# A change to a kernel

A Trainium2 kernel in raw Bass. Each change is traced through the code before it is run; then its result is given, and at the end why.

## The inputs

From the reference program:

~~~python
D_MODEL = 1024
BATCH = 1
SEQ = 256
DEPTH = 2
DEC_BATCH = 8
DEC_SEQ = 1
PAST_LEN = 2048
PAGE_SIZE = 128
GLA_HEADS = 4
GLA_DK = D_MODEL // 2 // GLA_HEADS
GLA_DV = D_MODEL // GLA_HEADS
GLA_RANK = 16
GLA_NORMALIZER = 16.0
GLA_CHUNK = 64
ATT_HEADS = 16
ATT_KV_HEADS = 4
ATT_DH = D_MODEL // ATT_HEADS
IDX_HEADS = 8
IDX_DH = 64
TOPK_MAX = 256
ATT_QBLK = 32
N_BUCKETS = 32
MAX_DISTANCE = 128
N_EXPERTS = 64
TOP_K = 8
N_GROUPS = 8
TOPK_GROUPS = 4
EXPERT_FF = 256
SHARED_FF = 256
ROUTE_SCALE = 2.5
MOE_BLK = 128
EPS = 1e-6
N_GLA_LAYERS = (DEPTH + 1) // 2
N_DSA_LAYERS = DEPTH // 2
kernel_name = 'gla_dsa_moe_hybrid_step'
~~~

## The kernel

This version passes the check below. Parts that the changes do not touch are left out, as marked.

~~~python
from contextlib import ExitStack
import math
import numpy as np
import concourse.bass as bass
from concourse import mybir
from concourse.bass import IndirectOffsetOnAxis, ds
F32 = mybir.dt.float32
BF16 = mybir.dt.bfloat16
I32 = mybir.dt.int32
U32 = mybir.dt.uint32
ALU = mybir.AluOpType
ACT = mybir.ActivationFunctionType
AX = mybir.AxisListType.X
P = 128
D = 1024
KT = D // P
SEQ, DEC = 256, 8
TOK = SEQ + DEC
TP = 3 * P
TT = 3
GH, GDK, GDV, CH = 4, 128, 256, 64
NE, TOPK, NG, TOPG, FF = 64, 8, 8, 4, 256
CAP = 64
# ... lines 24 to 27 left out
AH, KVH, DH, IH, IDH = 16, 4, 64, 8, 64
PAGE, NPG = 128, 16
PAST = PAGE * NPG
ROW = 4
WS = 4
THIRD = 2048
NEG = -1e30
GONE = -2e38
# ... lines 36 to 42 stand in the diff
    CONST[_name] = (_n, _w)
    _n += _w
NCONST = _n
def bucket(dist):
    dist = max(dist, 0)
# ... lines 48 to 50 left out
def distance_onehot():
    c = np.zeros((32, 384), np.float32)
    for y in range(384):
        c[bucket(255 - y), y] = 1
    return c
def constants():
    c = {k: np.zeros((P, w), np.float32) for k, (_, w) in CONST.items()}
# ... lines 58 to 65 stand in the diff
    c["valid"][:] = (np.arange(3)[None, :] * P + p) < TOK
    c["pcol"][:] = p
    c["jcol"][:] = (p >= CAP) + OOB
    c["iota"][:] = np.arange(NOV)[None, :]
    c["scanm"][:] = (np.arange(256) % CH != 0)[None, :]
# ... lines 71 to 84 left out
    return np.concatenate([c[k] for k in CONST], axis=1)
VROW = {"mix": 0, "ffn": 16, "final": 32, "gnorm": 40, "bg2": 42, "lng": 46, "lnb": 47}
def build(nc, ins, outs):
    ctx = ExitStack()
    with ctx:
        def sb(name, shape, dt=F32):
            return ctx.enter_context(nc.sbuf_tensor(name, shape, dt))
        sems = {}
        def S(name):
            if name not in sems:
                sems[name] = ctx.enter_context(nc.semaphore(name))
            return sems[name]
        class Chain:
            def __init__(self, eng, name):
                self.eng, self.sem, self.n, self.base = eng, S(name), 0, None
            def __call__(self, ins):
                ins.then_inc(self.sem, 1)
# ... lines 102 to 111 left out
        PS = ctx.enter_context(nc.psum_tensor("PS", [P, 8, 512], F32))
        cst = sb("cst", [P, NCONST])
        K = {k: cst[:, o:o + w] for k, (o, w) in CONST.items()}
        ring = sb("ring", [P, WS, 3, THIRD])
        xT = sb("xT", [P, KT, TOK])
        hT = sb("hT", [P, KT, TP])
        modT2 = sb("modT", [P, 2, 48, 9])
        modA = sb("modA", [P, KT, 9])
        cT = sb("cT", [P, KT, 32])
        vT = sb("vT", [P, 48])
        bT = sb("bT", [P, 96])
        rstd = sb("rstd", [P, TOK])
        mrow = sb("mrow", [P, 3 * 256])
# ... lines 125 to 131 stand in the diff
            at = [0]
            def take(*shape, dt=F32):
                n = int(np.prod(shape))
                words = n if dt != BF16 else (n + 1) // 2
                ap = arena[:, at[0]:at[0] + words]
# ... lines 137 to 149 left out
        dv = Chain(dve, "dve_chain")
        ac = Chain(act, "act_chain")
        def bank(i, n=512):
            return PS[:, i, 0:n]
        def bc(ap, axis, n):
            ap = ap.unsqueeze(axis)
            shape = list(ap.shape)
            shape[axis] = n
            return ap.broadcast_to(shape)
        class Ring:
            def __init__(self):
                self.next, self.loads, self.uses = 0, [0] * WS, [0] * WS
            def slot(self):
# ... lines 163 to 166 left out
        prior = {}
# ... lines 168 to 176 left out
        def load_item(item, thirds):
# ... lines 178 to 180 left out
            for t, src in enumerate(thirds):
                dst = ring[:, s, t, :]
                if len(src.shape) == 3:
                    dst = dst.rearrange("p (k n) -> p k n", n=src.shape[2])
                sp.dma_start(dst, src).then_inc(S(f"slot_loaded{s}"), 16)
# ... lines 186 to 209 left out
        hk, hv = GH * GDK, GH * GDV
        w_in = ins["gla_w_in"][0]
        w_dsa = ins["dsa_w_in"][0]
        tk = carver()
# ... lines 214 to 218 left out
        def sp_setup():
            sp.dma_start(cst[:], ins["consts"]).then_inc(S("setup_in"), 16)
            sp.dma_start(crow[0:1, :], ins["c_prompt"]).then_inc(S("setup_in"), 16)
            sp.dma_start(crow[1:9, :], ins["c_sample"]).then_inc(S("setup_in"), 16)
            for name, key, n in (("norm_mix", "mix", 16), ("norm_ffn", "ffn", 16)):
                r = VROW[key]
                sp.dma_start(vrow[r:r + n, :], ins[name].rearrange("l (k p) -> (l k) p", p=P)).then_inc(S("setup_in"), 16)
            sp.dma_start(vrow[32:40, :], ins["norm_final"].rearrange("(k p) -> k p", p=P)).then_inc(S("setup_in"), 16)
            sp.dma_start(vrow[40:42, :], ins["gla_gnorm"].rearrange("l (k p) -> (l k) p", p=P)).then_inc(S("setup_in"), 16)
            sp.dma_start(vrow[42:46, :], ins["gla_b_g2"].rearrange("l (k p) -> (l k) p", p=P)).then_inc(S("setup_in"), 16)
            for r, name in ((46, "dsa_idx_ln_g"), (47, "dsa_idx_ln_b")):
                for half in range(2):
                    sp.dma_start(vrow[r:r + 1, 64 * half:64 * half + 64], ins[name]).then_inc(S("setup_in"), 16)
            sp.dma_start(brow[0:96, :], ins["b_ada"].rearrange("l (k p) -> (l k) p", p=P)).then_inc(S("setup_in"), 16)
# ... lines 233 to 255 left out
        def dve_setup():
# ... lines 257 to 259 left out
            dve.tensor_copy(triB[:], K["tri"])
            dve.memset(onesB[:], 1.0)
            dve.tensor_copy(slotB[:], K["slot"])
# ... lines 263 to 266 left out
            for t in range(TT):
                n = P if t < 2 else DEC
                for half in range(2):
                    dve.wait_ge(S("setup_turned"), 2 * t + half + 2)
# ... lines 271 to 276 left out
        def pe_ada(l, items=range(8)):
# ... lines 278 to 280 left out
            for i in items:
                item = it_ada[l][i]
                s, _ = item
# ... lines 284 to 301 left out
        def act_ada(l, items=range(8)):
            if l and 0 in items:
                act.wait_ge(S("route_dve"), RD[0]["mask"] + 1)
            for i in items:
# ... lines 306 to 311 left out
                act.copy(mrow[:, 512:768], PS[:, 1, 0:256]).then_inc(S("mod_rows"), 1)
        def dve_ada(l, items=range(8)):
            for i in items:
                dve.wait_ge(S("mod_fold"), 8 * l + i + 1)
                dve.tensor_tensor(modT2[:, l, 6 * i:6 * i + 6, :],
                                  PS[:, 2, 0:96].rearrange("p (k c) -> p k c", c=16)[:, :, 0:9],
                                  bc(bT[:, 48 * l + 6 * i:48 * l + 6 * i + 6], 2, 9), ALU.add).then_inc(S("mod_T"), 1)
# ... lines 319 to 322 left out
        def act_norm(n, sqbuf, b):
            if n in (1, 3):
                for k in range(KT):
                    act.wait_ge(S("mix_added"), 8 * (n // 2) + k + 1)
                    act.activation(sqbuf[:, k, :], xT[:, k, :], ACT.Square).then_inc(S("x_sq"), 1)
            else:
                act.wait_ge(S("x_new"), n + 1)
                act.activation(sqbuf[:], xT[:], ACT.Square).then_inc(S("x_sq"), 1)
            act.wait_ge(S("x_ms"), n + 1)
            act.activation(rstd[:], PS[:, b, 0:TOK], ACT.Sqrt, bias=K["eps"]).then_inc(S("x_rms"), 1)
# ... lines 333 to 342 left out
        def dve_norm(n, l, part, b):
            modT = modT2[:, l]
            shift, scale = modT[:, 24 * part:24 * part + 8, :], modT[:, 24 * part + 8:24 * part + 16, :]
# ... lines 346 to 351 left out
            for k in range(KT):
                dve.tensor_scalar(hT[:, k, 0:SEQ], hT[:, k, 0:SEQ], modA[:, k, 0:1], shift[:, k, 0:1], ALU.mult, ALU.add)
            dv(dve.tensor_tensor(hT[:, :, SEQ:TOK], hT[:, :, SEQ:TOK], modA[:, :, 1:9], ALU.mult))
            dve.tensor_tensor(hT[:, :, SEQ:TOK], hT[:, :, SEQ:TOK], shift[:, :, 1:9], ALU.add).then_inc(S("h_ready"), 1)
        def add_gated(k, src, modT, g0, tmp):
            dve.scalar_tensor_tensor(out=xT[:, k, 0:SEQ], in0=src[:, 0:SEQ], scalar=modT[:, g0 + k, 0:1],
                                     in1=xT[:, k, 0:SEQ], op0=ALU.mult, op1=ALU.add)
            dv(dve.tensor_tensor(tmp, src[:, SEQ:TOK], modT[:, g0 + k, 1:9], ALU.mult))
# ... lines 360 to 388 stand in the diff
        def sp_gla():
            for i, item in enumerate(it_gla):
                load_item(item, [cols(w_in, 768 * i + 256 * t) for t in range(3)])
            for i, item in enumerate(it_gout):
                load_512(item, ins["gla_w_out"][0], 512 * i)
        def pe_gla():
            pe.wait_ge(S("h_ready"), 1)
            pe.wait_ge(S("small_in"), 64)
            for k in range(KT):
                m = pe.matmul(PS[0:16, 0, 0:TOK], wg1[:, k, :], hT[:, k, 0:TOK], start=(k == 0), stop=(k == KT - 1))
            m.then_inc(S("gla_pe"), 1)
            pe.wait_ge(S("gla_dve"), GD["g1_out"] + 1)
            for h in range(GH):
                m = pe.matmul(PS[:, 4 + h, 0:TOK], wg2[0:16, h * P:(h + 1) * P], g1T[0:16, :], start=True, stop=True)
            m.then_inc(S("gla_pe"), 1)
            for m_ in range(24):
# ... lines 405 to 495 stand in the diff
                if k % 4 == 0:
                    item_ready(pe, item)
                if k >= 4:
                    pe.wait_ge(S("mix_added"), 8 * n + k - 3)
                w3 = third(item[0], (k % 4) // 2)
                for kk in range(KT):
                    m = pe.matmul(PS[:, 4 + k % 4, 0:TOK], w3[:, kk, (k % 2) * P:(k % 2 + 1) * P], src[:, kk, :],
# ... lines 503 to 505 left out
                    pe_norm_tile(2 * n + 1, k - 2)
                if k % 4 == 3:
                    pe.wait_ge(S("mix_out"), 8 * n + k + 1)
                    pe.sem_inc(S(f"slot_used{item[0]}"), 1)
            for k in range(KT - 2, KT):
# ... lines 511 to 518 stand in the diff
                dve.wait_ge(S("mix_out"), 8 * n + k + 1)
                add_gated(k, PS[:, 4 + k % 4, :], modT2[:, n], 16, tmp)
                dve.sem_inc(S("mix_added"), 1)
            dve.sem_inc(S("x_new"), 1)
        def dve_gla():
            dve.wait_ge(S("bias_out"), 16)
            dve.wait_ge(S("gla_pe"), GP["g1"] + 1)
            dve.tensor_copy(g1T[0:16, :], PS[0:16, 0, 0:TOK]).then_inc(S("gla_dve"), 1)
            for m_ in range(16):
                dve.wait_ge(S("proj"), m_ + 1)
                src = PS[:, m_ % 4, 0:TOK]
                if m_ < 4:
                    ins_ = dve.tensor_scalar(pT[:, m_, :], src, GDK ** -0.5, None, ALU.mult)
                else:
                    ins_ = dve.tensor_copy(pT[:, m_, :], src)
                ins_.then_inc(S("proj_dve"), 1)
                if m_ == 5:
                    dve.wait_ge(S("softplus"), 1)
                    for h in range(GH):
                        dv(dve.tensor_tensor_scan(cL[:, h, :], K["scanm"], Lg[:, h, 0:SEQ], 0.0, ALU.mult, ALU.add))
# ... lines 539 to 600 stand in the diff
            act.wait_ge(S("gla_pe"), GP["z"] + 1)
            for h in range(GH):
                ins_ = act.activation(Lg[:, h, :], PS[:, 4 + h, 0:TOK], ACT.Exp, bias=nb[:, h:h + 1], scale=-1.0)
            ac(ins_)
            act.activation(Lg, Lg, ACT.Ln, bias=K["ones"][:, 0:1], scale=1.0).then_inc(S("softplus"), 1)
            act.wait_ge(S("softplus"), 1)
            act.activation(eg, Lg[:, :, SEQ:TOK], ACT.Exp, scale=-1 / 16)
# ... lines 608 to 640 stand in the diff
            for i in range(NS):
                pool.wait_ge(S(f"sstate_out{i}"), 16 * len(range(i, DEC, NS)))
        def store_state(b):
            pool.wait_ge(S("sstate"), b + 1)
            pool.dma_start(outs["gla_s"][0, b].rearrange("h d v -> d h v"), sbuf[b % NS]).then_inc(S(f"sstate_out{b % NS}"), 16)
        tk = carver()
# ... lines 647 to 652 left out
        tk.at[0] = 4096
# ... lines 654 to 656 left out
        tk.at[0] = 8192
# ... lines 658 to 669 left out
        Sel = [tk(TT, 7, P, dt=BF16) for _ in range(2)]
# ... lines 671 to 687 left out
        y_d = [nc.dram_tensor(f"y_rows{l}", (TOK * TOPK * 2, D // 2), F32, kind="Internal").ap() for l in range(2)]
# ... lines 689 to 704 left out
        def load_expert(s, e, l, sem):
            for t, src in enumerate(expert_w(l, e)):
                dst = ring[:, s, t, :]
                if t == 2:
                    dst = dst.rearrange("p (k n) -> p k n", k=2)
                sp.dma_start(dst, src).then_inc(sem, 16)
        def sp_router(l):
            if l:
                sp.wait_ge(S("mix_in"), 2)
            else:
                sp.wait_ge(S("mod_fold"), 8)
            sp.dma_start(wr, ins["moe_w_router"][l].rearrange("(k p) e -> p k e", p=P)).then_inc(S("route_w"), 16)
            sp.dma_start(rb, ins["moe_router_bias"][l:l + 1, :].broadcast_to([P, NE])).then_inc(S("route_w"), 16)
# ... lines 718 to 873 left out
        def pe_combine(l):
            pe.wait_ge(S("acc"), PER["acc"] * l + 1)
            pe.matmul(PS[:, 2, 0:TOPK], K["expand"][0:DEC, :], Wk[0:DEC, 2, :], start=True, stop=True).then_inc(S("acc_T"), 1)
            pe.wait_ge(S("acc"), PER["acc"] * l + 2)
            pe.transpose(PS[:, 3, 0:P], accS.rearrange("p c n -> p (c n)"), K["ident"]).then_inc(S("acc_T"), 1)
# ... lines 879 to 888 left out
        def dve_route(l):
# ... lines 890 to 902 left out
            dv(dve.tensor_tensor(c2, c2, bc(K["gtri"], 1, TT), ALU.mult))
# ... lines 904 to 954 left out
            dve.memset(gidx, 0)
            dv(dve.tensor_copy(MV[:, :, :, 2], Rall.rearrange("p t b -> p b t")))
            for i in range(7):
                if l == 1 and i == 3:
                    dve_shared(l)
# ... lines 960 to 966 stand in the diff
                    dve_ada(1, [i - 1])
            dve.wait_ge(S("sel_used"), PER["sel_used"] * l + 7)
            halves = [slice(CAP * b, CAP * b + CAP) for b in range(2)]
            pairs = lambda a: a.rearrange("p (m b) c -> p b m c", b=2)
# ... lines 971 to 993 left out
        def dve_experts(l):
            def body(i, n, h2, u, over):
# ... lines 996 to 1001 left out
                dve.tensor_copy(ysb[b], bank(6 + b)).then_inc(M(l, "ysb"), 1)
            main_and_overflow(dve, l, body, True)
        def dve_combine(l):
# ... lines 1005 to 1028 left out
            for T in range(2):
                if T:
                    dve.wait_ge(S("acc_T"), PER["acc_T"] * l + (T + 2))
                for half in range(2):
                    dve.wait_ge(S(f"y_in{half}"), PER["y_in0"] * l + 16 * (T + 1))
                    for r in range(4):
                        src, w = yb[half][:, r, :], Wk[:, T, 4 * half + r:4 * half + r + 1]
# ... lines 1036 to 1054 left out
        def act_route(l):
            act.wait_ge(S("route_pe"), PER["route_pe"] * l + RP[l]["logits"] + 1)
            act.activation(s_, PS[:, 0, 0:192].rearrange("p (t e) -> p t e", e=NE), ACT.Exp, scale=-1.0).then_inc(S("route_exp"), 1)
            for T in range(TT):
                n = P if T < 2 else DEC
                act.wait_ge(S("route_pe"), PER["route_pe"] * l + RP[l]["hrow_T"] + (T + 1))
                act.copy(hrow[0:n, T, :], PS[0:n, 1 + 2 * T:3 + 2 * T, :].rearrange("p b n -> p (b n)")).then_inc(S("hrow_sb"), 1)
# ... lines 1062 to 1064 left out
            act.activation(sgS, PS[:, 4:6, 0:TOK], ACT.Silu).then_inc(S("sh_silu"), 1)
# ... lines 1066 to 1083 left out
        def act_combine(l):
            act.wait_ge(S("all_scattered"), PER["all_scattered"] * l + 1)
            for k in range(TOPK):
                src = y_d[l].rearrange("(t k j) n -> t k (j n)", k=TOPK, j=2)[SEQ:TOK, k, :].rearrange("t (f n) -> t f n", n=64)
                act.dma_start(yS[:, k, :], src).then_inc(S("y_in2"), 16)
            for T in range(2):
                for half in range(2):
                    if T:
                        act.wait_ge(S("y_used"), PER["y_used"] * l + (2 * (T - 1) + half + 1))
                    src = y_d[l].rearrange("(t k j) n -> t k (j n)", k=TOPK, j=2)[T * P:(T + 1) * P, 4 * half:4 * half + 4, :]
# ... lines 1094 to 1120 left out
        bias_d = nc.dram_tensor("bias_rows", (AH, P, 384), F32, kind="Internal").ap()
# ... lines 1122 to 1142 left out
        tk = carver()
# ... lines 1144 to 1165 left out
        tk = carver()
        tk.at[0] = DSA0
# ... lines 1168 to 1194 left out
        def sp_dsa():
# ... lines 1196 to 1210 left out
            for h in range(0, AH, 4):
                src = bias_d[h:h + 4].rearrange("h p f -> h (p f)")[:, 127:127 + 383 * P].rearrange("h (p f) -> p h f", f=383)[:, :, 0:256]
# ... lines 1213 to 1235 left out
        def pe_dsa():
# ... lines 1237 to 1422 left out
            for jj in range(4):
                for b in range(DEC):
                    pe.wait_ge(S(vsem[b][0]), vsem[b][1] + 16 * (jj + 1))
                    for pg in range(4):
                        m = pe.matmul(sums(b), PT[:, jj * 4 + pg, AH * b:AH * (b + 1)], vraw[b][:, pg, :], start=False, stop=(jj == 3 and pg == 3),
                                      skip_group_check=True)
# ... lines 1429 to 1437 left out
        def dve_dsa():
# ... lines 1439 to 1471 left out
            for rnd in range(8):
                src = sc if rnd == 0 else sw
# ... lines 1474 to 1481 left out
            for it in range(8):
# ... lines 1483 to 1488 left out
                src = PS[:, 0:2, :].rearrange("p b (g n) -> p (b g) n", g=2)[:, :, 0:n]
# ... lines 1490 to 1508 left out
            for Pq in range(2):
                for r in range(2):
                    q = slice(64 * r, 64 * r + 64)
                    dst = Qs[q, Pq, :].rearrange("p (b x) -> p b x", x=144)[:, :, (2 * Pq + r) * 4:(2 * Pq + r) * 4 + 4]
# ... lines 1513 to 1516 left out
            dve.tensor_tensor(xi[0:DEC, :].rearrange("p (b h) -> p b h", h=IH), bc(w8[0:DEC, :], 1, DEC), bc(K["ident"][0:DEC, 0:DEC], 2, IH), ALU.mult)
# ... lines 1518 to 1586 left out
            for kv in range(KVH):
                for g in range(4):
                    q = slice(32 * g, 32 * g + AH)
                    dst = Osel[q, :].rearrange("p (b c d) -> p b c d", b=2, c=2)[:, :, 0]
                    src = PS[q, 1, :].rearrange("p (b k d) -> p k b d", b=2, k=KVH)[:, kv]
# ... lines 1592 to 1673 left out
        def sp_final():
            for T in range(TT):
                n = P if T < 2 else DEC
                sp.wait_ge(S("dsa_dve"), DVE_STEP[f"row{T}"])
                dst = outs["y_p"][0, T * P:(T + 1) * P, :] if T < 2 else outs["y_s"][:, 0, :]
# ... lines 1679 to 1682 left out
        def _(sp_):
# ... lines 1684 to 1702 left out
        def _(pe_):
# ... lines 1704 to 1719 left out
        def _(dve_):
# ... lines 1721 to 1742 left out
        def _(act_):
# ... lines 1744 to 1760 left out
        def _(pool_):
# ... lines 1762 to 1774 left out
def kernel(**inputs):
# ... lines 1776 to 1780 left out
    arrays, ins, outs = {}, {}, {}
    for name in _INS:
        a = _np.ascontiguousarray(inputs[name])
        arrays[f"in_{name}"] = a
        ins[name] = nc.dram_tensor(f"in_{name}", a.shape, _mybir.dt.from_np(a.dtype), kind="ExternalInput").ap()
    arrays["in_consts"] = constants()
    ins["consts"] = nc.dram_tensor("in_consts", (P, NCONST), F32, kind="ExternalInput").ap()
    arrays["in_onehot"] = distance_onehot()
    ins["onehot"] = nc.dram_tensor("in_onehot", (32, 384), F32, kind="ExternalInput").ap()
    for name, shape in _OUTS:
        outs[name] = nc.dram_tensor(f"out_{name}", shape, F32, kind="ExternalOutput").ap()
# ... lines 1792 to 1794 left out
~~~

## The check

Each version is built for the chip and then run in the instruction-level simulator with its race detector on. The run must end, and the outputs must be finite and agree with the reference within bounds. A version can fail by a data race, a semaphore race, a deadlock, NaN or inf, wrong values, a read of memory that it has not written, or a refusal by the build. The simulator fills memory that was never written with NaN and refuses most reads of bytes that still belong to an earlier tile.

## Change 1, to the kernel above

~~~diff
--- before.py
+++ after.py
@@ -36,7 +36,7 @@
 ROUTE_SCALE = 2.5
 CONST = {}
 _n = 0
-for _name, _w in (("ident", 128), ("tri", 128), ("gmask", 64), ("slot", 128), ("fold", 9), ("gtri", 64),
+for _name, _w in (("ident", 128), ("tri", 128), ("gmask", 128), ("slot", 64), ("fold", 9), ("gtri", 64),
                   ("valid", 3), ("pcol", 1), ("jcol", 1), ("iota", NOV), ("scanm", 256),
                   ("ohs", 129), ("expand", 128), ("hsum", 8), ("cau", 128), ("row", 1), ("kvsel", 4), ("ones", 1), ("ones1024", 128),
                   ("ones256", 128), ("blk64", 128), ("expt", 8), ("eps", 1)):
@@ -58,8 +58,8 @@
     p, f = np.arange(P)[:, None], np.arange(P)[None, :]
     c["ident"][:] = p == f
     c["tri"][:] = p < f
-    c["gmask"][:] = (p % CH) <= np.arange(CH)[None, :]
-    c["slot"][:] = f % CAP + 1
+    c["gmask"][:] = (p // CH == f // CH) & (p <= f)
+    c["slot"][:] = np.arange(CAP)[None, :] + 1
     c["fold"][:] = (p % 32) == np.arange(9)[None, :]
     g = np.arange(64)
     c["gtri"][:] = ((g % 8) < (g // 8))[None, :]
@@ -125,7 +125,7 @@
         shT = sb("shT", [P, KT, TOK])
         triB = sb("triB", [P, P], BF16)
         onesB = sb("onesB", [P, P], BF16)
-        slotB = sb("slotB", [P, P], BF16)
+        slotB = sb("slotB", [P, CAP], BF16)
         AW = 17088
         arena = sb("arena", [P, AW])
         def carver(width=AW):
@@ -360,29 +360,31 @@
             dv(dve.tensor_tensor(xT[:, k, SEQ:TOK], xT[:, k, SEQ:TOK], tmp, ALU.add))
         tk = carver()
         pT = tk(24, TOK)
-        qe, ke, qb, kd = (tk(GH, SEQ) for _ in range(4))
-        cL = tk(GH, SEQ)
-        dL = tk(GH, SEQ)
+        qe, ke, qb, cL, kd, dL = (tk(GH, SEQ) for _ in range(6))
         vtok = tk(2, hv)
         kdt = tk(2, hk)
-        attS = tk(2, GH, CH)
-        Sst = tk(GH, GDV)
+        attS = tk(2, GH, P)
+        vv = tk(2, GDV)
         eg = sb("eg", [P, GH, DEC])[:]
         oT = shT
-        wg1 = Sst.rearrange("p h v -> p (h v)")[:, TOK:TOK + P].rearrange("p (k n) -> p k n", k=KT)
-        wg2 = dL.rearrange("p h t -> p (h t)")[:, 0:hk]
-        g1T = Sst.rearrange("p h v -> p (h v)")[:, 0:TOK]
-        kdt0 = 6336 + 4 * 1024 + 2 * 1024 + 2048
-        Lg = arena[:, kdt0:kdt0 + GH * TOK].rearrange("p (h t) -> p h t", h=GH)
-        kmask = arena[:, 6336:6336 + DEC * hk].rearrange("p (b n) -> p b n", b=DEC)
-        osq = arena[:, 6336:6336 + KT * TOK].rearrange("p (k t) -> p k t", k=KT)
-        ktok8 = cL.rearrange("p h t -> p (h t)")[:, 0:hk]
-        vtok8 = dL.rearrange("p h t -> p (h t)")
-        NS = 5
-        sbuf = [arena[:, o:o + 1024].rearrange("p (h v) -> p h v", h=GH) for o in (8 * TOK, 8 * TOK + 1024, 4 * TOK)]
-        sbuf += [hT.rearrange("p k t -> p (k t)")[:, o:o + 1024].rearrange("p (h v) -> p h v", h=GH) for o in (0, 1024)]
-        GP = {'g1': 0, 'z': 1, 'v_T': 2, 'kd_T': 4, 'att': 6, 'kv8_T': 8, 'o_ms': 9}
-        GD = {'g1_out': 0, 'dL': 1, 'dE': 2, 'kd': 3, 'v_tok': 4, 'kd_tok': 6, 'att_out': 8, 'kmask': 10, 'o_all': 11}
+        flat = lambda a: a.rearrange("p a b -> p (a b)")
+        Sst = [flat(a).rearrange("p (h v) -> p h v", h=GH) for a in (ke, qe)]
+        kd0 = 6336 + 4 * 1024
+        kmask = arena[:, kd0:kd0 + 2048].rearrange("p (b j n) -> p b j n", b=DEC, j=2)
+        junk = flat(cL)[:, 0:GDV]
+        qm = rstd[:, 0:256].rearrange("p (h b c) -> p h b c", h=GH, c=DEC)
+        on = [hT.rearrange("p k t -> p (k t)")[:, D * T:D * T + (D if T < 2 else GDV)] for T in range(TT)]
+        oms, ors = modA[:, 0, :], modA[:, 1, :]
+        lg0 = kd0 + 2048 + 2048
+        Lg = arena[:, lg0:lg0 + GH * TOK].rearrange("p (h t) -> p h t", h=GH)
+        spare = arena[:, 16064:17088]
+        g1T = spare[:, 0:TOK]
+        wg1 = spare[:, TOK:TOK + P].rearrange("p (k n) -> p k n", k=KT)
+        wg2 = flat(dL)[:, 0:hk]
+        NS = 4
+        sbuf = [arena[:, o:o + 1024].rearrange("p (h v) -> p h v", h=GH) for o in (0, 1024, 8 * TOK, 8 * TOK + 1024)]
+        GP = {'g1': 0, 'z': 1, 'v_T': 2, 'kd_T': 4, 'att': 6, 'kv8_T': 8}
+        GD = {'g1_out': 0, 'dL': 1, 'dE': 2, 'kd': 3, 'v_tok': 4, 'kd_tok': 6, 'att_out': 8, 'kmask': 10}
         def sp_gla_small():
             sp.dma_start(wg1, w_in[:, 2 * hk + 2 * hv:].rearrange("(k p) n -> p k n", p=P)).then_inc(S("small_in"), 16)
             sp.dma_start(wg2[0:16, :], ins["gla_w_g2"][0]).then_inc(S("small_in"), 16)
@@ -405,91 +407,131 @@
                 item = it_gla[m_ // 6]
                 if m_ % 6 == 0:
                     item_ready(pe, item)
-                if 4 <= m_ < 20:
+                if 4 <= m_ < 16:
                     pe.wait_ge(S("proj_dve"), m_ - 3)
-                elif m_ >= 20:
-                    pe.wait_ge(S("proj_act"), m_ - 19)
+                elif m_ == 16:
+                    pe.wait_ge(S("proj_dve"), 16)
+                elif m_ >= 18:
+                    pe.wait_ge(S("proj_act"), m_ - 17)
+                b = m_ % 4 if m_ < 16 else m_ % 2
                 w3 = third(item[0], (m_ % 6) // 2)
                 for k in range(KT):
-                    m = pe.matmul(PS[:, m_ % 4, 0:TOK], w3[:, k, (m_ % 2) * P:(m_ % 2 + 1) * P], hT[:, k, 0:TOK],
+                    m = pe.matmul(PS[:, b, 0:TOK], w3[:, k, (m_ % 2) * P:(m_ % 2 + 1) * P], hT[:, k, 0:TOK],
                                   start=(k == 0), stop=(k == KT - 1))
                 m.then_inc(S("proj"), 1)
                 if m_ % 6 == 5:
                     pe.wait_ge(S("proj"), m_ + 1)
                     pe.sem_inc(S(f"slot_used{item[0]}"), 1)
-            pe.wait_ge(S("proj_dve"), 16)
-            pe.wait_ge(S("proj_act"), 8)
-            for T in range(2):
-                for j in range(8):
-                    m = pe.transpose(PS[:, 2 * T + j // 4, (j % 4) * P:(j % 4 + 1) * P], pT[:, 8 + j, T * P:(T + 1) * P], K["ident"])
-                m.then_inc(S("gla_pe"), 1)
-            pe.wait_ge(S("gla_dve"), GD["kd"] + 1)
-            for T in range(2):
-                for h in range(GH):
-                    m = pe.transpose(PS[:, 4 + T, h * P:(h + 1) * P], kd[:, h, T * P:(T + 1) * P], K["ident"])
-                m.then_inc(S("gla_pe"), 1)
-            for T in range(2):
-                for h in range(GH):
-                    for o in range(2):
-                        c = 2 * T + o
-                        m = pe.matmul(PS[64 * o:64 * o + 64, 6 + T, h * CH:(h + 1) * CH], ke[:, h, c * CH:(c + 1) * CH],
-                                      qe[:, h, c * CH:(c + 1) * CH], start=True, stop=True)
-                m.then_inc(S("gla_pe"), 1)
-            pe.wait_ge(S("gla_dve"), GD["v_tok"] + 2)
-            pe.wait_ge(S("gla_dve"), GD["kd_tok"] + 2)
-            pe.wait_ge(S("gla_dve"), GD["att_out"] + 2)
-            for c in range(4):
-                T, o = c // 2, c % 2
-                r = slice(64 * o, 64 * o + 64)
-                if c >= 2:
-                    pe.wait_ge(S("o_out"), c - 1)
-                if c:
-                    pe.wait_ge(S("state"), c)
-                for h in range(GH):
-                    m = pe.matmul(PS[:, 4 + 2 * (c % 2) + h // 2, (h % 2) * GDV:(h % 2 + 1) * GDV], kdt[r, T, h * P:(h + 1) * P],
-                                  vtok[r, T, h * GDV:(h + 1) * GDV], start=True, stop=True)
-                m.then_inc(S("upd"), 1)
-                for h in range(GH):
-                    for v in range(2):
-                        j = 2 * h + v
-                        dst = PS[:, c % 2, j * CH:(j + 1) * CH]
-                        m = pe.matmul(dst, vtok[r, T, j * P:(j + 1) * P], attS[r, T, h, :], start=True, stop=(c == 0))
-                        if c:
-                            m = pe.matmul(dst, Sst[:, h, v * P:(v + 1) * P], qb[:, h, c * CH:(c + 1) * CH], start=False, stop=True)
-                m.then_inc(S("o"), 1)
-            pe.wait_ge(S("o_out"), 4)
-            for h in range(GH):
-                m = pe.transpose(PS[0:DEC, 2, h * P:(h + 1) * P], pT[:, 4 + h, SEQ:TOK], K["ident"])
-            for j in range(8):
-                m = pe.transpose(PS[0:DEC, j // 4, (j % 4) * P:(j % 4 + 1) * P], pT[:, 8 + j, SEQ:TOK], K["ident"])
-            m.then_inc(S("gla_pe"), 1)
-            pe.wait_ge(S("gla_dve"), GD["kmask"] + 1)
-            pe.wait_ge(S("state"), 4)
-            for b in range(DEC):
-                B0 = 4 + 2 * (b % 2)
-                if b >= 2:
-                    pe.wait_ge(S("sstate"), b - 1)
-                for h in range(GH):
-                    m = pe.matmul(PS[:, B0 + h // 2, (h % 2) * GDV:(h % 2 + 1) * GDV], kmask[0:DEC, b, h * P:(h + 1) * P],
-                                  vtok8[0:DEC, h * GDV:(h + 1) * GDV], start=True, stop=True)
-                m.then_inc(S("outer"), 1)
-                if b >= 1:
-                    pe_sample_o(b - 1)
-            pe_sample_o(DEC - 1)
-            pe.wait_ge(S("o_sq"), 1)
-            for h in range(GH):
-                for v in range(2):
-                    m = pe.matmul(PS[:, h, 0:TOK], K["ones256"], osq[:, 2 * h + v, :], start=(v == 0), stop=(v == 1))
-            m.then_inc(S("gla_pe"), 1)
+                if m_ >= 16:
+                    pe_gla_core(m_ - 16)
+            pe_gla_rest()
             pe.wait_ge(S("mix_in"), 1)
             pe_out_proj(it_gout, oT[:, :, :], 0)
+        def pe_gla_core(step):
+            if step == 0:
+                for T in range(2):
+                    for j in range(8):
+                        m = pe.transpose(PS[:, 2 + 2 * T + j // 4, (j % 4) * P:(j % 4 + 1) * P], pT[:, 8 + j, T * P:(T + 1) * P], K["ident"])
+                    m.then_inc(S("gla_pe"), 1)
+            elif step == 1:
+                pe.wait_ge(S("gla_dve"), GD["kd"] + 1)
+                for T in range(2):
+                    for h in range(GH):
+                        m = pe.transpose(PS[:, 6 + T, h * P:(h + 1) * P], kd[:, h, T * P:(T + 1) * P], K["ident"])
+                    m.then_inc(S("gla_pe"), 1)
+            elif step == 2:
+                pe.wait_ge(S("gla_dve"), GD["v_tok"] + 1)
+                for T in range(2):
+                    for h in range(GH):
+                        m = pe.matmul(PS[:, 2 + T, h * P:(h + 1) * P], ke[:, h, T * P:(T + 1) * P], qe[:, h, T * P:(T + 1) * P], start=True, stop=True)
+                    m.then_inc(S("gla_pe"), 1)
+            elif step == 3:
+                pe.wait_ge(S("gla_dve"), GD["v_tok"] + 2)
+                for h in range(GH):
+                    q = slice(64 * (h % 2), 64 * (h % 2) + DEC)
+                    pe.matmul(PS[q, 4, (h // 2) * P:(h // 2 + 1) * P], pT[:, 4 + h, SEQ:TOK], K["ident"], start=True, stop=True)
+                    for v in range(2):
+                        m = pe.matmul(PS[q, 5, (h // 2) * GDV + v * P:(h // 2) * GDV + (v + 1) * P], pT[:, 8 + 2 * h + v, SEQ:TOK], K["ident"], start=True, stop=True)
+                m.then_inc(S("gla_pe"), 1)
+            elif step == 4:
+                pe.wait_ge(S("gla_dve"), GD["kmask"] + 1)
+                pe_updates(0)
+            elif step == 5:
+                pe_within(0)
+            elif step == 6:
+                pe_across(1)
+            elif step == 7:
+                pe_updates(1)
+        def pe_updates(T):
+            if T:
+                pe.wait_ge(S("state"), 2 * T)
+            for h in range(GH):
+                for o in range(2):
+                    r = slice(CH * o, CH * o + CH)
+                    m = pe.matmul(PS[:, 2 + 2 * o + h // 2, (h % 2) * GDV:(h % 2 + 1) * GDV], kdt[r, T, h * P:(h + 1) * P],
+                                  vtok[r, T, h * GDV:(h + 1) * GDV], start=True, stop=True)
+            m.then_inc(S("upd"), 1)
+        def pe_within(T):
+            if T:
+                pe.wait_ge(S("on_ready"), 1)
+            for h in range(GH):
+                m = pe.matmul(PS[:, 6 + h // 2, (h % 2) * GDV:(h % 2 + 1) * GDV], attS[:, T, h, :], vtok[:, T, h * GDV:(h + 1) * GDV],
+                              start=True, stop=False, skip_group_check=True)
+        def pe_across(c):
+            pe.wait_ge(S("state"), c)
+            q = slice(CH * (c % 2), CH * (c % 2) + CH)
+            for h in range(GH):
+                m = pe.matmul(PS[q, 6 + h // 2, (h % 2) * GDV:(h % 2 + 1) * GDV], qb[:, h, c * CH:(c + 1) * CH], Sst[(c - 1) % 2][:, h, :],
+                              start=False, stop=True, skip_group_check=True)
+            m.then_inc(S("across"), 1)
+        def pe_gla_rest():
+            pe_within(1)
+            pe_across(2)
+            pe_across(3)
+            pe.wait_ge(S("state"), 4)
+            pe.wait_ge(S("proj_act"), 8)
+            for h in range(GH):
+                pe.matmul(PS[32 * h:32 * h + 32, 0, 0:GDV], hT[:, h, TOK:TOK + 32], cst[:, 0:GDV], start=True, stop=False, skip_group_check=True)
+            pe_outer(0)
+            pe_outer(1)
+            pe_turn_on(0, 0, 1, 1)
+            pe_sample_o(0)
+            pe_outer(2)
+            pe_turn_on(0, 1, 1, 1)
+            pe_sample_o(1)
+            pe_outer(3)
+            pe_turn_on(1, 0, 6, 2)
+            pe_turn_on(1, 1, 7, 2)
+            pe_sample_o(2)
+            for b in range(4, DEC):
+                pe_outer(b)
+                pe_sample_o(b - 1)
+            pe_sample_o(DEC - 1)
+            pe.wait_ge(S("on_ready"), 3)
+            for v in range(2):
+                m = pe.transpose(PS[:, 1, v * P:(v + 1) * P], on[2][:, v * P:(v + 1) * P], K["ident"])
+            m.then_inc(S("on_turned"), 1)
+        def pe_outer(b):
+            if b >= 2:
+                pe.wait_ge(S("sstate"), b - 1)
+            for j in range(2):
+                for o in range(2):
+                    r = slice(64 * o, 64 * o + DEC)
+                    m = pe.matmul(PS[:, 2 + 2 * (b % 2) + o, j * GDV:(j + 1) * GDV], kmask[r, b, j, :], vv[r, j, :], start=True, stop=True)
+            m.then_inc(S("outer"), 1)
         def pe_sample_o(b):
             pe.wait_ge(S("sstate"), b + 1)
             for h in range(GH):
-                for v in range(2):
-                    m = pe.matmul(PS[:, 3, (2 * h + v) * DEC + b:(2 * h + v) * DEC + b + 1], sbuf[b % NS][:, h, v * P:(v + 1) * P],
-                                  pT[:, h, SEQ + b:SEQ + b + 1], start=True, stop=True)
+                m = pe.matmul(PS[32 * h:32 * h + DEC, 0, 0:GDV], qm[:, h, b, :], sbuf[b % NS][:, h, :], start=False, stop=(b == DEC - 1),
+                              skip_group_check=True)
             m.then_inc(S("so"), 1)
+        def pe_turn_on(T, half, b, ready):
+            pe.wait_ge(S("on_ready"), ready)
+            if half and b == 1:
+                pe.wait_ge(S("on_used"), 1)
+            for j in range(4):
+                m = pe.transpose(PS[:, b, j * P:(j + 1) * P], on[T][:, (4 * half + j) * P:(4 * half + j + 1) * P], K["ident"])
+            m.then_inc(S("on_turned"), 1)
         def pe_out_proj(items, src, n):
             for k in range(KT):
                 item = items[k // 4]
@@ -511,8 +553,6 @@
                 pe_norm_tile(2 * n + 1, k)
         def dve_out_proj(n):
             if n == 0:
-                for i in range(3, NS):
-                    dve.wait_ge(S(f"sstate_out{i}"), 16 * len(range(i, DEC, NS)))
                 dve.memset(hT[:, :, TOK:TP], 0.0)
             tmp = modA[:, 0, 0:8]
             for k in range(KT):
@@ -539,62 +579,100 @@
                     c4 = cL.rearrange("p h (c t) -> p (h c) t", t=CH)
                     d4 = dL.rearrange("p h (c t) -> p (h c) t", t=CH)
                     dve.tensor_tensor(d4, c4, c4[:, :, 31:32].broadcast_to([P, GH * 4, CH]), ALU.subtract).then_inc(S("gla_dve"), 1)
-            dve.wait_ge(S("proj_dve"), 16)
-            dve.wait_ge(S("exps"), 2)
-            q4, k4 = pT[:, 0:4, 0:SEQ], pT[:, 4:8, 0:SEQ]
-            dve.tensor_tensor(qe, qe, q4, ALU.mult)
-            dve.tensor_tensor(ke, ke, k4, ALU.mult)
-            c4 = cL.rearrange("p h (c t) -> p (h c) t", t=CH)
-            d4 = dL.rearrange("p h (c t) -> p (h c) t", t=CH)
-            dve.tensor_tensor(d4, c4, c4[:, :, 63:64].broadcast_to([P, GH * 4, CH]), ALU.subtract).then_inc(S("gla_dve"), 1)
-            dve.wait_ge(S("exps"), 4)
-            dve.tensor_tensor(qb, q4, cL, ALU.mult)
-            dve.tensor_tensor(kd, dL, k4, ALU.mult).then_inc(S("gla_dve"), 1)
+                if m_ == 9:
+                    dve.wait_ge(S("exps"), 2)
+                    dve.tensor_tensor(d4, c4, c4[:, :, 63:64].broadcast_to([P, GH * 4, CH]), ALU.subtract).then_inc(S("gla_dve"), 1)
+                if m_ == 12:
+                    dve.wait_ge(S("proj_dve"), 8)
+                    dve.wait_ge(S("exps"), 4)
+                    q4, k4 = pT[:, 0:4, 0:SEQ], pT[:, 4:8, 0:SEQ]
+                    dve.tensor_tensor(qe, qe, q4, ALU.mult)
+                    dve.tensor_tensor(ke, ke, k4, ALU.mult)
+                    dve.tensor_tensor(qb, q4, cL, ALU.mult)
+                    dve.tensor_tensor(kd, dL, k4, ALU.mult).then_inc(S("gla_dve"), 1)
+            dv(dve.memset(rstd[:, 0:256], 0.0))
+            for b in range(DEC):
+                ins_ = dve.tensor_copy(qm[:, :, b, b], pT[:, 0:4, SEQ + b])
+            dv(ins_)
             for T in range(2):
                 dve.wait_ge(S("gla_pe"), GP["v_T"] + T + 1)
-                dve.tensor_copy(vtok[:, T, :], PS[:, 2 * T:2 * T + 2, :].rearrange("p b n -> p (b n)")).then_inc(S("gla_dve"), 1)
+                dve.tensor_copy(vtok[:, T, :], PS[:, 2 + 2 * T:4 + 2 * T, :].rearrange("p b n -> p (b n)")).then_inc(S("gla_dve"), 1)
             for T in range(2):
                 dve.wait_ge(S("gla_pe"), GP["kd_T"] + T + 1)
-                dve.tensor_copy(kdt[:, T, :], bank(4 + T)).then_inc(S("gla_dve"), 1)
+                dve.tensor_copy(kdt[:, T, :], bank(6 + T)).then_inc(S("gla_dve"), 1)
             for T in range(2):
                 dve.wait_ge(S("gla_pe"), GP["att"] + T + 1)
-                dve.scalar_tensor_tensor(out=attS[:, T, :, :], in0=PS[:, 6 + T, 0:256].rearrange("p (h t) -> p h t", h=GH),
+                dve.scalar_tensor_tensor(out=attS[:, T, :, :], in0=bank(2 + T).rearrange("p (h t) -> p h t", h=GH),
                                          scalar=3e38, in1=bc(K["gmask"], 1, GH), op0=ALU.min, op1=ALU.mult).then_inc(S("gla_dve"), 1)
-            for c in range(4):
-                dve.wait_ge(S("upd"), c + 1)
-                if c:
-                    dve.wait_ge(S("o"), c + 1)
-                for h in range(GH):
-                    src = PS[:, 4 + 2 * (c % 2) + h // 2, (h % 2) * GDV:(h % 2 + 1) * GDV]
-                    if c == 0:
-                        ins_ = dve.tensor_copy(Sst[:, h, :], src)
-                    else:
-                        ins_ = dve.scalar_tensor_tensor(out=Sst[:, h, :], in0=Sst[:, h, :], scalar=cL[:, h, c * CH + 63:c * CH + 64],
-                                                        in1=src, op0=ALU.mult, op1=ALU.add)
-                ins_.then_inc(S("state"), 1)
-                dve.wait_ge(S("state"), c + 1)
             dve.wait_ge(S("gla_pe"), GP["kv8_T"] + 1)
-            dve.tensor_copy(vtok8[0:DEC, :], PS[0:DEC, 0:2, :].rearrange("p b n -> p (b n)"))
-            dv(dve.tensor_copy(ktok8[0:DEC, :], PS[0:DEC, 2, :]))
-            dve.tensor_tensor(kmask[0:DEC], bc(ktok8[0:DEC, :], 1, DEC), bc(K["ident"][0:DEC, 0:DEC], 2, hk), ALU.mult).then_inc(S("gla_dve"), 1)
-            for b in range(DEC):
-                dve.wait_ge(S("outer"), b + 1)
-                dve.wait_ge(S(f"sstate_in{b % NS}"), 16 * (b // NS + 1))
-                for h in range(GH):
-                    ins_ = dve.scalar_tensor_tensor(out=sbuf[b % NS][:, h, :], in0=sbuf[b % NS][:, h, :], scalar=eg[:, h, b:b + 1],
-                                                    in1=PS[:, 4 + 2 * (b % 2) + h // 2, (h % 2) * GDV:(h % 2 + 1) * GDV],
-                                                    op0=ALU.mult, op1=ALU.add)
-                ins_.then_inc(S("sstate"), 1)
-            dve.wait_ge(S("so"), DEC)
-            dve.tensor_copy(oT[:, :, SEQ:TOK], PS[:, 3, 0:64].rearrange("p (j b) -> p j b", b=DEC)).then_inc(S("gla_dve"), 1)
-            rs4 = pT[:, 0:4, :]
-            dve.wait_ge(S("o_rms"), 1)
-            dv(dve.reciprocal(rs4, rs4))
-            for j in range(8):
-                ins_ = dve.scalar_tensor_tensor(out=oT[:, j, :], in0=oT[:, j, :], scalar=vT[:, 40 + j % 2:41 + j % 2],
-                                                in1=pT[:, j // 2, :], op0=ALU.mult, op1=ALU.mult)
-            dv(ins_)
-            dve.tensor_tensor(oT[:], oT[:], pT[:, 16:24, :], ALU.mult).then_inc(S("mix_in"), 1)
+            for o in range(2):
+                r = slice(64 * o, 64 * o + DEC)
+                dve.tensor_copy(vv[r], PS[r, 5, :].rearrange("p (j v) -> p j v", j=2))
+            for o in range(2):
+                r = slice(64 * o, 64 * o + DEC)
+                ins_ = dve.tensor_tensor(kmask[r], bc(PS[r, 4, 0:256].rearrange("p (j n) -> p j n", j=2), 1, DEC),
+                                         K["fold"][r, 0:DEC].unsqueeze(2).unsqueeze(3).broadcast_to([DEC, DEC, 2, P]), ALU.mult)
+            ins_.then_inc(S("gla_dve"), 1)
+            dve.wait_ge(S("gla_dve"), GD["kmask"] + 1)
+            dve_state(0)
+            dve_state(1)
+            dve_on(0)
+            dve_state(2)
+            dve_state(3)
+            dve_sample(0)
+            dve_sample(1)
+            dve_on(1)
+            dve_mix(0, 0, 1)
+            dve_sample(2)
+            dve_mix(0, 1, 1)
+            dve_sample(3)
+            dve_mix(1, 0, 6)
+            dve_mix(1, 1, 7)
+            for b in range(4, DEC):
+                dve_sample(b)
+            dve.wait_ge(S("o_rms"), 3)
+            dv(dve.reciprocal(ors[:, 0:1], oms[:, 0:1]))
+            dve.tensor_scalar(on[2], PS[:, 0, 0:GDV], ors[:, 0:1], None, ALU.mult).then_inc(S("on_ready"), 1)
+            dve.wait_ge(S("on_turned"), 5)
+            for v in range(2):
+                ins_ = dve.tensor_tensor(oT[:, v::2, SEQ:TOK], PS[:, 1, v * P:(v + 1) * P].rearrange("p (h x) -> p h x", h=GH)[:, :, 0:DEC],
+                                         pT[:, 16 + v:24:2, SEQ:TOK], ALU.mult)
+            ins_.then_inc(S("mix_in"), 1)
+        def dve_state(c):
+            dve.wait_ge(S("upd"), c // 2 + 1)
+            if c >= 2:
+                dve.wait_ge(S("across"), c - 1)
+            for h in range(GH):
+                src = PS[:, 2 + 2 * (c % 2) + h // 2, (h % 2) * GDV:(h % 2 + 1) * GDV]
+                if c == 0:
+                    ins_ = dve.tensor_copy(Sst[0][:, h, :], src)
+                else:
+                    ins_ = dve.scalar_tensor_tensor(out=Sst[c % 2][:, h, :], in0=Sst[(c - 1) % 2][:, h, :], scalar=cL[:, h, c * CH + 63:c * CH + 64],
+                                                    in1=src, op0=ALU.mult, op1=ALU.add)
+            ins_.then_inc(S("state"), 1)
+            dve.wait_ge(S("state"), c + 1)
+        def dve_on(T):
+            dve.wait_ge(S("o_rms"), T + 1)
+            if T == 0:
+                dve.wait_ge(S("proj"), 24)
+            dv(dve.reciprocal(ors[:, 0:GH], oms[:, 0:GH]))
+            for h in range(GH):
+                ins_ = dve.tensor_scalar(on[T][:, h * GDV:(h + 1) * GDV], PS[:, 6 + h // 2, (h % 2) * GDV:(h % 2 + 1) * GDV], ors[:, h:h + 1], None, ALU.mult)
+            ins_.then_inc(S("on_ready"), 1)
+        def dve_mix(T, half, b):
+            if T == 0 and half == 0:
+                dve.wait_ge(S("r_scaled"), 1)
+            dve.wait_ge(S("on_turned"), 2 * T + half + 1)
+            dve.tensor_tensor(oT[:, 4 * half:4 * half + 4, T * P:(T + 1) * P], bank(b).rearrange("p (j t) -> p j t", t=P),
+                              pT[:, 16 + 4 * half:20 + 4 * half, T * P:(T + 1) * P], ALU.mult).then_inc(S("on_used"), 1)
+        def dve_sample(b):
+            dve.wait_ge(S("outer"), b + 1)
+            dve.wait_ge(S(f"sstate_in{b % NS}"), 16 * (b // NS + 1))
+            for h in range(GH):
+                ins_ = dve.scalar_tensor_tensor(out=sbuf[b % NS][:, h, :], in0=sbuf[b % NS][:, h, :], scalar=eg[:, h, b:b + 1],
+                                                in1=PS[:, 2 + 2 * (b % 2) + h % 2, (h // 2) * GDV:(h // 2 + 1) * GDV],
+                                                op0=ALU.mult, op1=ALU.add)
+            ins_.then_inc(S("sstate"), 1)
         def act_gla():
             nb = eg.rearrange("p h b -> p (h b)")[:, 0:4]
             ac(act.mul(nb, vT[:, 42:46], -1.0))
@@ -608,33 +686,41 @@
             act.wait_ge(S("gla_dve"), GD["dL"] + 1)
             act.activation(qe, dL, ACT.Exp, scale=-1 / 16).then_inc(S("exps"), 1)
             act.activation(ke, dL, ACT.Exp, scale=1 / 16).then_inc(S("exps"), 1)
-            for m_ in range(16, 24):
-                act.wait_ge(S("proj"), m_ + 1)
-                act.activation(pT[:, m_, :], PS[:, m_ % 4, 0:TOK], ACT.Silu).then_inc(S("proj_act"), 1)
             act.wait_ge(S("gla_dve"), GD["dE"] + 1)
             act.activation(dL, dL, ACT.Exp, scale=1 / 16).then_inc(S("exps"), 1)
             act.activation(cL, cL, ACT.Exp, scale=-1 / 16).then_inc(S("exps"), 1)
-            for c in range(4):
-                act.wait_ge(S("o"), c + 1)
-                act.copy(oT[:, :, c * CH:(c + 1) * CH], bank(c % 2).rearrange("p (j t) -> p j t", t=CH)).then_inc(S("o_out"), 1)
-            act.wait_ge(S("gla_dve"), GD["o_all"] + 1)
-            act.wait_ge(S("o_out"), 4)
-            act.activation(osq, oT[:], ACT.Square).then_inc(S("o_sq"), 1)
-            act.wait_ge(S("gla_pe"), GP["o_ms"] + 1)
-            act.activation(pT[:, 0:4, :], PS[:, 0:4, 0:TOK], ACT.Sqrt, bias=K["eps"]).then_inc(S("o_rms"), 1)
+            for m_ in range(16, 24):
+                act.wait_ge(S("proj"), m_ + 1)
+                act.activation(pT[:, m_, :], PS[:, m_ % 2, 0:TOK], ACT.Silu).then_inc(S("proj_act"), 1)
+            for T in range(TT):
+                if T < 2:
+                    act.wait_ge(S("across"), 2 * T + 1)
+                    for h in range(GH):
+                        ins_ = act.activation(junk, PS[:, 6 + h // 2, (h % 2) * GDV:(h % 2 + 1) * GDV], ACT.Square, accum_out=oms[:, h:h + 1])
+                    ac(ins_)
+                    act.activation(oms[:, 0:GH], oms[:, 0:GH], ACT.Sqrt, bias=K["eps"], scale=1 / GDV).then_inc(S("o_rms"), 1)
+                else:
+                    act.wait_ge(S("so"), DEC)
+                    ac(act.activation(junk, PS[:, 0, 0:GDV], ACT.Square, accum_out=oms[:, 0:1]))
+                    act.activation(oms[:, 0:1], oms[:, 0:1], ACT.Sqrt, bias=K["eps"], scale=1 / GDV).then_inc(S("o_rms"), 1)
+                act.wait_ge(S("on_ready"), T + 1)
             for i in range(NS):
                 act.wait_ge(S(f"sstate_out{i}"), 16 * len(range(i, DEC, NS)))
             act.wait_ge(S("out_pool"), 16)
         def pool_gla():
+            pool.wait_ge(S("gla_dve"), GD["kmask"] + 1)
+            for b in range(NS):
+                pool.dma_start(sbuf[b], ins["state_gla"][0, b].rearrange("h d v -> d h v")).then_inc(S(f"sstate_in{b}"), 16)
+            pool.wait_ge(S("proj_act"), 8)
+            for v in range(2):
+                ins_ = pool.tensor_scalar(pT[:, 16 + v:24:2, :], pT[:, 16 + v:24:2, :], vT[:, 40 + v:41 + v], None, ALU.mult)
+            ins_.then_inc(S("r_scaled"), 1)
             pool.wait_ge(S("state"), 4)
-            pool.dma_start(outs["gla_p"][0, 0].rearrange("h d v -> d h v"), Sst).then_inc(S("out_pool"), 16)
-            pool.wait_ge(S("gla_pe"), GP["kv8_T"] + 1)
-            pool.wait_ge(S("gla_dve"), GD["kd"] + 1)
-            for b in range(DEC):
-                if b >= NS:
-                    store_state(b - NS)
-                    pool.wait_ge(S(f"sstate_out{b % NS}"), 16 * (b // NS))
-                    pool.wait_ge(S("so"), b - NS + 1)
+            pool.dma_start(outs["gla_p"][0, 0].rearrange("h d v -> d h v"), Sst[1]).then_inc(S("out_pool"), 16)
+            for b in range(NS, DEC):
+                store_state(b - NS)
+                pool.wait_ge(S(f"sstate_out{b % NS}"), 16 * (b // NS))
+                pool.wait_ge(S("so"), b - NS + 1)
                 pool.dma_start(sbuf[b % NS], ins["state_gla"][0, b].rearrange("h d v -> d h v")).then_inc(S(f"sstate_in{b % NS}"), 16)
             for b in range(DEC - NS, DEC):
                 store_state(b)
@@ -960,7 +1046,7 @@
                 if i >= 2:
                     dve.wait_ge(S("sel_used"), PER["sel_used"] * l + i - 1)
                 for T in range(TT):
-                    ins_ = dve.tensor_tensor(Sel[i % 2][:, T].rearrange("p m (b s) -> p (m b) s", b=2), bc(slotB[:, 0:CAP], 1, 14),
+                    ins_ = dve.tensor_tensor(Sel[i % 2][:, T].rearrange("p m (b s) -> p (m b) s", b=2), bc(slotB[:], 1, 14),
                                              bc(Qall[:, T, 14 * i:14 * i + 14], 2, CAP), ALU.is_equal)
                 ins_.then_inc(S("sel"), 1)
                 if l == 0 and i:
~~~

### Trace

1. Hunks in order.
- CONST: `gmask` 64→128, `slot` 128→64; total unchanged.
- `constants()`: gmask becomes block-causal, slot becomes a 64-wide row.
- `slotB` becomes `[P, CAP]`, and its reader in the router becomes `slotB[:]`.
- GLA carve: `Sst` is a pair laid over `ke` and `qe`; new `vv`, `junk`, `qm`, `on`, `oms/ors`, `spare`; `kmask` and `Lg` move; NS goes 5→4.
- PE: projections 16–23 use banks 0 and 1, with core steps in banks 2–7; new `pe_within`, `pe_across`, `pe_outer`, `pe_turn_on`; semaphores `across`, `on_ready`, `on_turned`, `on_used`.
- `dve_out_proj` drops its `sstate_out` waits.
- DVE: new order of `dve_state`, `dve_on`, `dve_mix`, `dve_sample`.
- ACT: `Square` into `junk` with `accum_out`, then `Sqrt`, replaces the oT copies and osq.
- Pool: early state loads, `r_scaled`, four slots.

2. Arena words. pT takes 24·264 = 6336. qe is at 6336, ke 7360, qb 8384, cL 9408, kd 10432, dL 11456, vtok 12480, kdt 14528, attS 15552, vv 16576, end 17088 = AW. It fits exactly. `kd0` = 10432, so kmask covers kd and dL. `lg0` = 14528, so Lg ends at 15584, over kdt and 32 words of attS. `spare` covers the attS tail and vv.

3. Is Lg still live when kdt is written? ACT reads it last for `eg`, ahead of its `exps` increments, and DVE scans it itself at m_=5. DVE writes kdt after `dve.wait_ge(S("exps"), 4)`. Closed by that wait. g1T and wg1 feed PE matmuls that precede the projections, so attS comes later too.

4. Could the counters deadlock? `gla_dve`: g1 1, dL 2, dE 3 (now at m_=9), kd 4 (m_=12), v_tok 5–6, kd_tok 7–8, att 9–10, kmask 11. These match GD. `gla_pe`: 1, 2, 3–4, 5–6, 7–8, 9, matching GP. At m_=12 DVE waits for exps 4; ACT reaches that on dE alone, before its Silu loop. Projection 16 waits `proj_dve` 16 and projection 18 waits `proj_act` 1. Step 2 needs v_tok 5 and step 4 needs 11, each from work already issued. No cycle appears.

5. PSUM banks in the core. Step 0 writes 2–5 and step 1 writes 6–7. Step 2 reuses 2–3 after v_tok gives 5; step 3 reuses 4–5 after 6. `pe_updates(0)` reuses 2–5 after kmask 11, which follows DVE's reads of attention and kv8. Ordered.

6. First trips of the state recurrence. DVE: `dve_state(0)` waits upd 1 and makes state 1. `dve_state(1)` waits only upd 1, already met, and reads `scalar=cL[:, h, c * CH + 63:c * CH + 64]`, so for h = 0 it reads cL[:, 0, 127]. PE at step 6: `pe_across(1)` waits `state` ≥ 1, not 2, and increments `across`. ACT then passes `act.wait_ge(S("across"), 2 * T + 1)` at 1 and writes `junk`.

7. Where is `junk`? `flat(cL)[:, 0:GDV]` with cL = [P, 4, 256] is words 9408–9663, all of head 0 of cL, column 127 included. Does a line order the read in `dve_state(1)` before that write? `across` 1 follows state 1, which `dve_state(0)` produced. State 2 is what `dve_state(1)` signals, and its first waiter is `pe_across(2)`, or `pe_updates(1)` with `state` 2; both come after `pe_across(1)` on PE. ACT's earlier waits concern exps, proj and dE, none of them after `dve_state(1)`. VectorE and ScalarE are independent processors joined only by semaphores. So the ACT write and the DVE read of cL[:, 0, 127] are unordered.

8. The later trips use the same bytes. `dve_on(0)` waits `o_rms` 1, so `dve_state(2)` and `dve_state(3)` read cL[:, 0, 191] and cL[:, 0, 255] after ACT has squared outputs into them. Head 0's decay is then wrong even on a lucky schedule, and so is `gla_p`.

9. Accumulation in banks 6–7. `pe_within` issues `start=True` for h = 0, then for h = 1 in the same bank. The Trainium skill's PSUM page says a first-flag matmul clears the written bits of the whole 2 KiB bank over the quadrants it writes. Then `pe_across(1)` for h = 0, with `start=False`, finds clear bits and overwrites its within-chunk part. Heads 0 and 2 lose it in chunks 1 and 3: finite, wrong values. `skip_group_check=True` only silences a check.

10. The opening of bank 0 in `pe_gla_rest` uses `hT[:, h, TOK:TOK + 32]` as a zero operand. Flat offsets are 264–295 for h = 0 and 648–679 for h = 1, inside on[0] (0–1023). `pe_within(1)` has already waited `on_ready` 1, so `dve_on(0)` has filled them. The product with `cst[:, 0:256]` (ident and tri) is not zero, and sample heads 0 and 1 gain it. The pads for h = 2 and 3 lie in on[1], which `dve_on(1)` writes only after `outer`; whether setup zeroed them is in left-out lines.

11. Remaining places. `dve_on(0)` overwrites hT after `proj` 24, so projection reads are closed. Sst[0] is rewritten by `dve_state(2)` after `across` 1, and Sst[1] by `dve_state(3)` after `across` 2. The sample loads over pT tiles 0–15 wait for kmask 11, past the qm copies, the v transposes and the kv8 turns. `qm` sits in rstd, which the first norm has finished with by `h_ready`. The Silu output is scaled by Pool before `dve_mix`, through `r_scaled`. For the dropped `sstate_out` waits, no sbuf slot lies in hT any more.

12. Ranking. Three faults stand. The unordered pair on cL head 0 exists on every schedule, since no semaphore path joins the two accesses, and the first `Square` meets it, ahead of any output comparison. The overwritten partial sums and the non-zero opener would show only as values at the end. The forecast is a data race between ACT's `junk` write and the decay scalar read in `dve_state(1)`, with wrong values behind it.

Verdict before the run: it fails with a data race (chance of passing: 3 in 100).

### Result

The version failed with a data race.

~~~text
RaceCondition: Single-core race (core 0)
WRITE(arena) without proper synchronization with prior op READ(arena) which is DVE instruction #103, but this WRITE is only synchronized with DVE instructions through #102.
Prior Instruction I-4184 : DVE TensorScalarPtr wait:S[upd]>=1 out=[dt.float32@arena_set+6336:[[17088, 128], [1, 256]]] in=[dt.float32@arena_set+7360:[[17088, 128], [1, 256]], dt.float32@arena_set+9535:[[17088, 128], [1, 1]], dt.float32@PS_set+2048:[[4096, 128], [1, 256]]] op0=AluOpType.mult reverse0=False op1=AluOpType.add reverse1=False apply_transpose=False is_tensor_scalar_addr=False is_scalar_tensor_tensor=True is_tensor_tensor_scan=False negate_second_output=False 
Current Instruction I-5786 : ACT Activation wait:S[across]>=1 out=[dt.float32@arena_set+9408:[[17088, 128], [1, 256]], dt.float32@modA_set:[[72, 128], [1, 1]]] in=[dt.float32@PS_set+3072:[[4096, 128], [1, 256]], 0, 1, 0] func=ActivationFunctionType.Square 
~~~

## Trying a fix

Steps 6 to 8 hold: I-5786 writes junk at arena+9408, width 256, over 9535, the decay scalar that I-4184 reads as DVE #103, ordered only through #102. Steps 9 and 10 name two value faults mended too: cleared partial sums and the non-zero opener. junk needs dead words.

~~~diff
--- before.py
+++ after.py
@@ -372,5 +372,5 @@
         kd0 = 6336 + 4 * 1024
         kmask = arena[:, kd0:kd0 + 2048].rearrange("p (b j n) -> p b j n", b=DEC, j=2)
-        junk = flat(cL)[:, 0:GDV]
+        junk = hT[:, 6, 0:GDV]
         qm = rstd[:, 0:256].rearrange("p (h b c) -> p h b c", h=GH, c=DEC)
         on = [hT.rearrange("p k t -> p (k t)")[:, D * T:D * T + (D if T < 2 else GDV)] for T in range(TT)]
@@ -457,8 +457,6 @@
                 pe.wait_ge(S("gla_dve"), GD["kmask"] + 1)
                 pe_updates(0)
-            elif step == 5:
-                pe_within(0)
             elif step == 6:
-                pe_across(1)
+                pe_outputs(0)
             elif step == 7:
                 pe_updates(1)
@@ -472,25 +470,22 @@
                                   vtok[r, T, h * GDV:(h + 1) * GDV], start=True, stop=True)
             m.then_inc(S("upd"), 1)
-        def pe_within(T):
+        def pe_outputs(T):
             if T:
                 pe.wait_ge(S("on_ready"), 1)
+            pe.wait_ge(S("state"), 2 * T + 1)
             for h in range(GH):
                 m = pe.matmul(PS[:, 6 + h // 2, (h % 2) * GDV:(h % 2 + 1) * GDV], attS[:, T, h, :], vtok[:, T, h * GDV:(h + 1) * GDV],
                               start=True, stop=False, skip_group_check=True)
-        def pe_across(c):
-            pe.wait_ge(S("state"), c)
-            q = slice(CH * (c % 2), CH * (c % 2) + CH)
-            for h in range(GH):
-                m = pe.matmul(PS[q, 6 + h // 2, (h % 2) * GDV:(h % 2 + 1) * GDV], qb[:, h, c * CH:(c + 1) * CH], Sst[(c - 1) % 2][:, h, :],
-                              start=False, stop=True, skip_group_check=True)
+                for c in range(max(1, 2 * T), 2 * T + 2):
+                    q = slice(CH * (c % 2), CH * (c % 2) + CH)
+                    m = pe.matmul(PS[q, 6 + h // 2, (h % 2) * GDV:(h % 2 + 1) * GDV], qb[:, h, c * CH:(c + 1) * CH], Sst[(c - 1) % 2][:, h, :],
+                                  start=False, stop=True, skip_group_check=True)
             m.then_inc(S("across"), 1)
         def pe_gla_rest():
-            pe_within(1)
-            pe_across(2)
-            pe_across(3)
+            pe_outputs(1)
             pe.wait_ge(S("state"), 4)
             pe.wait_ge(S("proj_act"), 8)
             for h in range(GH):
-                pe.matmul(PS[32 * h:32 * h + 32, 0, 0:GDV], hT[:, h, TOK:TOK + 32], cst[:, 0:GDV], start=True, stop=False, skip_group_check=True)
+                pe.matmul(PS[32 * h:32 * h + 32, 0, 0:GDV], hT[:, 6, TOK:TOK + 32], cst[:, 0:GDV], start=True, stop=False, skip_group_check=True)
             pe_outer(0)
             pe_outer(1)
@@ -591,4 +586,5 @@
                     dve.tensor_tensor(qb, q4, cL, ALU.mult)
                     dve.tensor_tensor(kd, dL, k4, ALU.mult).then_inc(S("gla_dve"), 1)
+            dve.memset(hT[:, 6, TOK:TOK + 32], 0.0)
             dv(dve.memset(rstd[:, 0:256], 0.0))
             for b in range(DEC):
@@ -695,5 +691,5 @@
             for T in range(TT):
                 if T < 2:
-                    act.wait_ge(S("across"), 2 * T + 1)
+                    act.wait_ge(S("across"), T + 1)
                     for h in range(GH):
                         ins_ = act.activation(junk, PS[:, 6 + h // 2, (h % 2) * GDV:(h % 2 + 1) * GDV], ACT.Square, accum_out=oms[:, h:h + 1])
~~~

ScalarE has waited for `proj` 24 before `junk`, now hT words 2304 to 2559, beyond on[2]. Each head finishes its sum before the next `start=True` in its bank, and the opener reads a pad cleared by DVE. `across` now ends at 2, which suits `dve_state(3)` and the changed ACT wait; `state` 3 needs only `across` 1, so no cycle arises. Left-out lines and a further hidden fault remain the risk. Chance of passing: 77 in 100.

The patched version failed with a data race.

~~~text
RaceCondition: Single-core race (core 0)
WRITE(hT) without proper synchronization with prior op WRITE(hT) which is Activation instruction #39, but this WRITE is only synchronized with Activation instructions through #36.
Prior Instruction I-5786 : ACT Activation wait:S[across]>=1 out=[dt.float32@hT_set+2304:[[3072, 128], [1, 256]], dt.float32@modA_set:[[72, 128], [1, 1]]] in=[dt.float32@PS_set+3072:[[4096, 128], [1, 256]], 0, 1, 0] func=ActivationFunctionType.Square 
Current Instruction I-5787 : ACT Activation out=[dt.float32@hT_set+2304:[[3072, 128], [1, 256]], dt.float32@modA_set+1:[[72, 128], [1, 1]]] in=[dt.float32@PS_set+3328:[[4096, 128], [1, 256]], 0, 1, 0] func=ActivationFunctionType.Square 
~~~

### A second try, on top of the first

The run shows the race on cL gone: I-5786 now writes hT+2304 and meets no unordered access there. A fault that the first one hid now shows. I-5787 writes the same 256 words of hT as Activation instruction #39, I-5786, and is ordered only through #36. The loop over `h` issues four `Square` activations into the one `junk`, while `ac(ins_)` stands after the loop and so orders only the last. Change 1 set this off with `accum_out` into a shared scratch: for T = 0 and T = 1, heads 1 to 3 each rewrite words whose earlier write has not been waited for. The T = 2 call has its own `ac`. A repair has to order every square behind its predecessor; `ac` on each does so without four scratch areas.

~~~diff
--- before.py
+++ after.py
@@ -693,6 +693,5 @@
                     act.wait_ge(S("across"), T + 1)
                     for h in range(GH):
-                        ins_ = act.activation(junk, PS[:, 6 + h // 2, (h % 2) * GDV:(h % 2 + 1) * GDV], ACT.Square, accum_out=oms[:, h:h + 1])
-                    ac(ins_)
+                        ac(act.activation(junk, PS[:, 6 + h // 2, (h % 2) * GDV:(h % 2 + 1) * GDV], ACT.Square, accum_out=oms[:, h:h + 1]))
                     act.activation(oms[:, 0:GH], oms[:, 0:GH], ACT.Sqrt, bias=K["eps"], scale=1 / GDV).then_inc(S("o_rms"), 1)
                 else:
~~~

Each square now raises the ACT chain, and the next starts only after that count, so all writes to `junk` are ordered, including those of T = 1 and T = 2. The `Sqrt` still follows the last square. The chain count grows by six, which matters only if a left-out line fixes it; likely none does. The remaining risk is a further fault behind this one, in the output transposes, the sample sums or later reuse of the arena. Chance of passing: 77 in 100.

The patched version passed the check.

The runs confirm that ordering each square clears the write-write race and that `junk` in hT clears the first; the patched version was not run on a chip. The first patch cures the fault that a chip could meet; the second changes no output and only gives the detector the order that it asks for. That `ac` waits for its own count stands in left-out lines of `Chain`, and the run bears it out. The first patch gives up the within-chunk products issued before `state` is awaited. "A repair has to order every square" is too strong, since separate outputs would need no `ac` per head. That `ac(ins_)` after the loop "orders only the last" is false: its one wait covers all four squares for what follows, but it stands between no two of them. "`state` 3 needs only `across` 1" is false: `dve_state(2)` also waits `upd` 2. The partial-sum and opener mends were never tested alone.

## Why change 1 failed

A scratch write on one engine must follow the last read of those bytes on another, by a semaphore path; the rule rests on the message and the code's waits. Before the change no square lay over cL: ACT squared into `osq`, after `o_all`, which DVE raised once the recurrence was over. In hT, the Silu loop has already waited `proj` 24, so no projection still reads the new `junk`.

The second rule comes from its message: the detector also asks for a wait or an explicit drain between two writes by ScalarE to the same bytes, and one `ac` after a loop puts neither between the writes inside it.

A chip would be harmed by the first: the Trainium skill's overview says engines run in parallel unless a semaphore joins them. Besides, `dve_on(0)` waits for the squares before `dve_state(2)` and `dve_state(3)` read head 0's decays, so those are wrong on any schedule (not run). The overlapping squares are harmful to no result by themselves, since nothing reads `junk`.

The trace in hindsight. The forecast was right. Steps 6 and 7 decided it. The trace passed over the four squares that share `junk` with one `ac` after them.

Step 1, "`kmask` and `Lg` move": only `kmask` moves, from 6336 to 10432. The old `kdt0` and the new `lg0` are both 14528, so `Lg` stays where it was.

Step 7, "its first waiter is `pe_across(2)`, or `pe_updates(1)`": DVE itself waits for state 2 at the end of `dve_state(1)`, and on PE `pe_updates(1)` comes first. "ACT's earlier waits concern exps, proj and dE": in `act_gla` ACT increments `exps` and waits on `gla_pe`, `softplus`, dL, dE and `proj`, and through `ac` on its own chain. The conclusion holds.

Step 9, "in chunks 1 and 3": `pe_across(2)` also finds the bits clear and overwrites, so chunks 1, 2 and 3 lose it. That fault was not run alone; the patched version finishes each head's sum before the next `start=True` in its bank.

Step 10's opener was not run alone either. The step leaves the pads for h = 2 and 3 to unprinted setup; the patched version clears the one pad that it reads, so it does not depend on those lines.

To carry over. When a change adds a discard output laid over an existing buffer, list every later read of those bytes, small per-partition scalars included, and check that the wait before the write follows the last of them. Check also that repeated writes to it are ordered among themselves.
